# A change to a kernel

A Trainium2 kernel in Tile for eight cores. Each change is traced through the code before it is run; then its result is given, and at the end why.

## The inputs

From the reference program:

~~~python
D_MODEL = 1024
BATCH = 1
SEQ = 1024
DEPTH = 2
CTX_LEN = 256
GRID_W = 64
N_MIXERS = 2
EPS = 1e-6
FN_EXPAND = 2
FN_WIDTH = FN_EXPAND * D_MODEL
FN_GROUPS = 8
FN_GROUP_DIM = FN_WIDTH // FN_GROUPS
DN_HEADS = 8
DN_DK = 128
DN_DV = 256
DN_QK_WIDTH = DN_HEADS * DN_DK
DN_V_WIDTH = DN_HEADS * DN_DV
DN_QKV_WIDTH = 2 * DN_QK_WIDTH + DN_V_WIDTH
DN_PROJ_WIDTH = DN_QKV_WIDTH + DN_V_WIDTH + 4 * DN_HEADS
DN_CONV = 3
DN_CHUNK = 64
N_FOURIER_LAYERS = (DEPTH + 1) // 2
N_DELTA_LAYERS = DEPTH // 2
kernel_name = "hybrid_fourier_gdn_prefix_backbone"
_drawn_inputs = setup_float32
def setup_float32(seed: int = 0) -> dict:
    key = jax.random.key(0)
    ks = jax.random.split(key, 20)
    f32 = jnp.float32
    D = D_MODEL
    nrm = lambda k, shape, s: jax.random.normal(k, shape, f32) * s
    log_dt = jax.random.uniform(ks[15], (N_DELTA_LAYERS, 2, DN_HEADS), f32,
                                math.log(1e-3), math.log(1e-1))
    dt = jnp.exp(log_dt)
    return {
        "x": nrm(ks[0], (BATCH, SEQ, D), 1.0),
        "c": nrm(ks[1], (BATCH, D), 1.0),
        "ctx": nrm(ks[2], (BATCH, CTX_LEN, D), 1.0),
        "c_ctx": nrm(ks[3], (D,), 1.0),
        "mod_w": nrm(ks[4], (DEPTH, D, 3 * D), 0.5 * D ** -0.5),
        "mod_b": nrm(ks[5], (DEPTH, 3 * D), 0.01),
        "norm_g": 1.0 + nrm(ks[6], (DEPTH, D), 0.01),
        "final_g": 1.0 + nrm(ks[7], (D,), 0.01),
        "fn_w_in": nrm(ks[8], (N_FOURIER_LAYERS, D, 2 * FN_WIDTH), D ** -0.5),
        "fn_w_grp": nrm(ks[9], (N_FOURIER_LAYERS, FN_GROUPS, FN_GROUP_DIM, FN_GROUP_DIM), FN_GROUP_DIM ** -0.5),
        "fn_w_out": nrm(ks[10], (N_FOURIER_LAYERS, FN_WIDTH, D), FN_WIDTH ** -0.5),
        "dn_w_in": nrm(ks[11], (N_DELTA_LAYERS, D, DN_PROJ_WIDTH), D ** -0.5),
        "dn_conv": nrm(ks[12], (N_DELTA_LAYERS, DN_CONV, DN_CONV, DN_QKV_WIDTH), 1.0 / DN_CONV),
        "dn_a_log": jnp.log(jax.random.uniform(ks[13], (N_DELTA_LAYERS, 2, DN_HEADS), f32, 1.0, 16.0)),
        "dn_dt_bias": dt + jnp.log(-jnp.expm1(-dt)),
        "dn_norm_g": 1.0 + nrm(ks[14], (N_DELTA_LAYERS, DN_DV), 0.01),
        "dn_w_out": nrm(ks[16], (N_DELTA_LAYERS, DN_V_WIDTH, D), DN_V_WIDTH ** -0.5),
    }
def setup_float32(seed=0):
    import zlib
    import numpy as np
    out = dict(_drawn_inputs(seed))
    spreads = {}
    factors = {'ctx': 29.168,
     'c_ctx': 29.956,
     'mod_b': 5.865,
     'norm_g': 8.0,
     'final_g': 34.193,
     'dn_norm_g': 59.831}
    for name, (base, spread) in spreads.items():
        noise = np.random.default_rng([zlib.crc32(name.encode()), seed]).standard_normal(out[name].shape)
        drawn = base * np.exp(spread * noise) if base else spread * noise
        out[name] = __import__('jax').numpy.asarray(drawn.astype(out[name].dtype))
    for name, factor in factors.items():
        out[name] = (out[name] * factor).astype(out[name].dtype)
    return out
def setup_inputs():
    return {k: jnp.asarray(v).astype(jnp.bfloat16) for k, v in setup_float32(0).items()}
~~~

## The kernel

This version passes the check below. Parts that the changes do not touch are left out, as marked.

~~~python
import itertools
from contextlib import ExitStack
import ml_dtypes
import numpy as np
import concourse.bass as bass
from concourse.replica_groups import PhysicalAddress, get_dma_mask_from_physical, logical_to_physical_core_id
from concourse import mybir
from concourse.kernels.custom_comms.mesh import (
    tile_mesh_allgather_device as allgather,
    tile_mesh_alltoall_device as alltoall,
)
F32 = mybir.dt.float32
BF = mybir.dt.bfloat16
# ... lines 14 to 17 left out
GROUPS = [list(range(8))]
EPS = 1e-6
# ... lines 20 to 28 left out
def constants():
# ... lines 30 to 32 left out
    le = (i[:, None] <= i[None]).astype(np.float64)
    ge = (i[:, None] >= i[None]).astype(np.float64)
    eye = np.eye(128)
    one = np.ones((128, 128))
# ... lines 37 to 48 left out
    ev = 2 * np.pi * ((l * 2 * a) % 1024) / 1024
# ... lines 50 to 57 left out
class Evac:
# ... lines 59 to 69 left out
    def copy(self, out, in_, n, scale=None, eng=None):
        if self.pick(n, eng) == "a":
            if scale is None:
                self.scalar.copy(out, in_)
            else:
                self.scalar.activation(out, in_, AF.Copy, scale=scale)
        elif scale is None:
            self.vector.tensor_copy(out, in_)
        else:
            self.vector.tensor_scalar(out, in_, scale, None, op0=ALU.mult)
# ... lines 80 to 84 left out
class Tables:
    def __init__(self, tc, scalar):
        self.tc, self.scalar, self.cur, self.users = tc, scalar, None, []
    def after(self, ins, name):
        self.tc.add_manual_dep(
            ins, name, mybir.DependencyInfo(mybir.DependencyClass.NoSync, mybir.DependencyReason.DATA), reason="table")
    def load(self, name):
        p = self.scalar.preload_act_table_set(name)
        for u in self.users:
            self.after(p.ins, u)
        self.cur, self.users = p.ins.name, []
# ... lines 96 to 111 left out
def kernel(tc, ins, outs):
    nc = tc.nc
    pid = nc.sync.partition_id()
    P, T, V, S = nc.gpsimd, InOrder(tc, nc.tensor), InOrder(tc, nc.vector), InOrder(tc, nc.scalar)
    ev = Evac(S, V)
    tb = Tables(tc, S)
    load = nc.sync.dma_start
# ... lines 119 to 123 left out
    with ExitStack() as stack:
        cst = stack.enter_context(tc.sbuf_pool(name="cst", bufs=1))
        ps = stack.enter_context(tc.psum_pool(name="ps", bufs=8))
        def bank(dt=F32, tag="b"):
            return ps.tile([128, 512 if dt == F32 else 1024], dt, name=tag, tag=tag, bufs=4)
        cb = cst.tile([128, cb_np.shape[1]], BF, name="cb")
        identf = cst.tile([128, 128], F32, name="identf")[:]
# ... lines 131 to 138 left out
        V.memset(eps_t[:], EPS)
        eps = eps_t[:, 0:1]
        tb.load(LOGEXP)
        def rsqrt(out, in_, tmp, scale):
            tb.act(tmp, in_, AF.Ln, scale=scale, bias=eps)
            tb.act(out, tmp, AF.Exp, scale=-0.5)
# ... lines 145 to 151 left out
        l0 = tc.sbuf_pool(name="l0", bufs=1)
# ... lines 153 to 160 left out
        hT = p0.tile([128, 8, 160], F32, name="hT")
# ... lines 162 to 168 left out
        load(out=cb[:, 0:128], in_=cb_d[:, 0:128])
        load(out=xs[:, 0, :], in_=ins["x"][0, bass.ds(pid * 128, 128), :])
        load(out=xs[0:32, 1, :], in_=ins["ctx"][0, bass.ds(pid * 32, 32), :])
        S.dma_start(out=vrow[0:8, :], in_=ins["c"][0].rearrange("(r p) -> r p", p=128))
        S.dma_start(out=vrow[8:16, :], in_=ins["c_ctx"][:].rearrange("(r p) -> r p", p=128))
        S.dma_start(out=vrow[16:32, :], in_=ins["norm_g"][:, :].rearrange("l (r p) -> (l r) p", p=128))
        S.dma_start(out=vrow[32:38, :], in_=ins["mod_b"][:, :].rearrange("l (r p) -> (l r) p", p=128))
        mw = [p0.tile([128, 8, 384], BF, name="mw")] * 2
        load(out=mw[0][:], in_=ins["mod_w"][0].rearrange("(k p) n -> p k n", p=128))
        w0 = p0.tile([128, 8, 2, 256], BF, name="w0")
        wi = ins["fn_w_in"][0].rearrange("(k p) n -> p k n", p=128)
        load(out=w0[:, :, 0, :], in_=wi[:, :, bass.ds(pid * 256, 256)])
        load(out=w0[:, :, 1, :], in_=wi[:, :, bass.ds(pid * 256 + 2048, 256)])
# ... lines 182 to 184 left out
        def behind(d, first, why):
            for x in d:
                tc.add_manual_dep(x.ins, first.name, mybir.DependencyInfo(
                    mybir.DependencyClass.Sync, mybir.DependencyReason.DATA), reason=why)
        def more_loads(first):
            d = []
            d.append(load(out=dfc[:], in_=dfc_d[:, :, :, :]))
            d.append(load(out=wg[:], in_=ins["fn_w_grp"][0, 0].rearrange("(k p) n -> p k n", p=128)))
            d.append(load(out=cb[:, 128:], in_=cb_d[:, 128:]))
            d.append(load(out=dft[:].rearrange("p l a b c -> p l (a b c)"), in_=dft_d[:, :, :]))
            d.append(load(out=mw[1][:], in_=ins["mod_w"][1].rearrange("(k p) n -> p k n", p=128)))
            wo = ins["fn_w_out"][0].rearrange("(r m p) n -> p r m n", p=128, m=2)
            for mt in range(2):
                for q in range(2):
                    d.append(load(out=wo0[:, 4 * q:4 * q + 4, mt, :], in_=wo[:, 4 * q:4 * q + 4, mt, :]))
            d += [
                load(out=wab[:], in_=wd[:, :, 6144:6176]),
                load(out=al[:, 0:2], in_=ins["dn_a_log"][0, :, 0].partition_broadcast(128)),
                load(out=al[:, 2:4], in_=ins["dn_dt_bias"][0, :, 0].partition_broadcast(128)),
                load(out=crow[0:9, :], in_=cw[:, bass.ds(pid * 128 + 1024, 128)]),
                load(out=w1[:, :, 0:128], in_=wd[:, :, bass.ds(pid * 128 + 1024, 128)]),
                load(out=w1[:, :, 128:256], in_=wd[:, :, bass.ds(pid * 128, 128)]),
                load(out=w1[:, :, 256:512], in_=wd[:, :, bass.ds(pid * 256 + 2048, 256)]),
                load(out=w1[:, :, 512:768], in_=wd[:, :, bass.ds(pid * 256 + 4096, 256)]),
            ]
            for ct, col in enumerate((pid * 128, pid * 256 + 2048, pid * 256 + 2176)):
                for j in range(4):
                    d.append(load(out=crow2[12 * ct + 3 * j:12 * ct + 3 * j + 3, :].rearrange("y (x c) -> y x c", x=3),
                                  in_=ins["dn_conv"][0][:, :, bass.ds(col + 32 * j, 32)]))
            behind(d, first, 'behind the gather')
            P.tensor_copy(identf, ident)
            P.memset(wb[:], 0.0)
            P.tensor_copy(wb[:, 128:160], ident[0:32, 0:32])
        w1 = cst.tile([128, 8, 768], BF, name="w1")
        wab = cst.tile([128, 8, 32], BF, name="wab")
        crow = p0.tile([9, 128], BF, name="crow")
# ... lines 221 to 238 stand in the diff
        nT = [p0.tile([128, 8, 2, 160], BF, name=f"nT{j}") for j in range(4)]
        sct = cst.tile([128, 16], BF, name="sct")
        vT = cst.tile([128, 38], F32, name="vT")
        ms = [cst.tile([128, 6], F32, name=f"ms{l}") for l in range(2)]
        def modulation(l):
            mb = bank()
            for t in range(3):
# ... lines 246 to 248 left out
            V.tensor_tensor(ms[l][:].rearrange("p (t c) -> p t c", c=2), mb[:, 0:6].rearrange("p (t c) -> p t c", c=2),
                            vT[:, 32 + 3 * l:35 + 3 * l].unsqueeze(2).to_broadcast([128, 3, 2]), op=ALU.add)
        def modulation_in(l):
            m = moda[l][:].rearrange("p r (t c) -> p (r t) c", c=2)
            for cnd in range(2):
                V.scalar_tensor_tensor(scl[l][:, cnd, :], m[:, 8:16, cnd], 1.0, vT[:, 16 + 8 * l:24 + 8 * l],
                                       op0=ALU.add, op1=ALU.mult)
# ... lines 256 to 260 left out
        with tc.collective(replica_groups=GROUPS, shared_outs=[t[:] for t in nT] + [moda[0][:]], sems=5) as cc:
            V.memset(ss[:], 1.0)
            S.activation(junk[:, 0, 0:512], xs[:, 0, 0:512], AF.Square, accum_out=ss[:, 0:1])
            V.scalar_tensor_tensor(junk[:, 1, 0:512], xs[:, 0, 512:1024], 1.0, xs[:, 0, 512:1024], op0=ALU.mult, op1=ALU.mult,
                                   accum_out=ss[:, 1:2])
            S.activation(junk[0:32, 0, 512:1024], xs[0:32, 1, 0:512], AF.Square, accum_out=ss[0:32, 2:3])
            V.scalar_tensor_tensor(junk[0:32, 1, 512:1024], xs[0:32, 1, 512:1024], 1.0, xs[0:32, 1, 512:1024], op0=ALU.mult,
                                   op1=ALU.mult, accum_out=ss[0:32, 3:4])
            V.tensor_tensor(ss[:, 4:6], ss[:, 0:4:2], ss[:, 1:4:2], op=ALU.add)
            rsqrt(ss[:, 6:8], ss[:, 4:6], ss[:, 4:6], 1.0 / 1024)
            for h in range(2):
                V.tensor_scalar(xn[:, 0, h * 512:(h + 1) * 512], xs[:, 0, h * 512:(h + 1) * 512], ss[:, 6:7], None, op0=ALU.mult)
                V.tensor_scalar(xn[0:32, 1, h * 512:(h + 1) * 512], xs[0:32, 1, h * 512:(h + 1) * 512], ss[0:32, 7:8], None, op0=ALU.mult)
            n0 = p0.tile([128, 8, 160], BF, name="n0")
            inc = []
            def send_n(j):
                tp = bank(BF)
                for k in range(2):
                    kk = 2 * j + k
                    T.transpose(tp[:, k * 160:k * 160 + 128], xn[:, 0, kk * 128:(kk + 1) * 128], ident)
                    T.transpose(tp[:, k * 160 + 128:k * 160 + 160], xn[0:32, 1, kk * 128:(kk + 1) * 128], ident[0:32, 0:32])
                ev.copy(n0[:, 2 * j:2 * j + 2, :].rearrange("p k t -> p (k t)"), tp[:, 0:320], 320, eng="ad"[j % 2])
                inc.append(cc.remote_dma_broadcast_einops(
                    nT[j][:].rearrange("p r k t -> p r (k t)"), n0[:, 2 * j:2 * j + 2, :].rearrange("p k t -> p (k t)"),
                    remote_sem=cc.sems[j], repeat="R p f -> S p R f"))
# ... lines 286 to 288 left out
            tb.load(SILU)
            tb.act(sct[:], vT[:, 0:16], AF.Silu)
            send_n(0)
            modulation(0)
            incm = cc.remote_dma_broadcast_einops(moda[0][:], ms[0][:], remote_sem=cc.sems[4], repeat="R p f -> S p R f")
            for j in range(1, 4):
                send_n(j)
            trigger = nc.cur_bb.bb.instructions[-1]
            cc.wait_inc(cc.sems[0], inc[0], acquire=[nT[0][:]])
            cc.wait_inc(cc.sems[4], incm, acquire=[moda[0][:]])
            for j in range(1, 4):
                cc.wait_inc(cc.sems[j], inc[j], acquire=[nT[j][:]])
# ... lines 301 to 304 left out
        for uz in range(2):
            for cnd in range(2):
                for k in range(8):
                    if uz and k % 2:
                        S.activation(ws[cnd][:, k, uz, :], w0[:, k, uz, :], AF.Copy, scale=scl[0][:, cnd, k:k + 1])
                    else:
                        V.tensor_scalar(ws[cnd][:, k, uz, :], w0[:, k, uz, :], scl[0][:, cnd, k:k + 1], None, op0=ALU.mult)
        bi = cst.tile([128, 2, 2, 2], F32, name="bi")
        def bias(uz, tag):
# ... lines 314 to 320 left out
            V.tensor_tensor(bi[:, uz, :, :], bi[:, uz, :, :], hl[:, :, 1, :], op=ALU.add)
# ... lines 322 to 335 left out
        for mt in range(2):
            ev.shift(u0[:, mt, :], ub[mt, 0][:], bi[:, 0, mt, 0:1], 512, eng="a")
            for pm_, op in ((0, ALU.add), (1, ALU.subtract)):
                V.scalar_tensor_tensor(uf[:, mt, pm_, :], ub[mt, 1][:], bi[:, 0, mt, 0:1], u0[:, mt, :], op0=ALU.add, op1=op)
# ... lines 340 to 376 left out
        def dft_ctx(mt):
            altb = bank()
            cbk = bank()
            for cs in range(2):
                for lt in range(2):
                    T.matmul(cbk[:, cs * 128:cs * 128 + 128],
                             lhsT=Ac[:, lt, cs * 256 + mt * 128:cs * 256 + (mt + 1) * 128],
                             rhs=dft[:, lt, cs, 0, 0:256:2], start=lt == 0, stop=lt == 1)
# ... lines 385 to 388 left out
            S.copy(qc[:, mt, :], cbk[:, 128:256])
            V.tensor_tensor(f[:, mt, 1024:1152], cbk[:, 0:128], qc[:, mt, :], op=ALU.subtract)
            V.tensor_tensor(f[:, mt, 1279:1152:-1], cbk[:, 1:128], qc[:, mt, 1:128], op=ALU.add)
            V.tensor_copy(f[:, mt, 1152:1153], altb[:, 1:2])
            V.tensor_copy(f[:, mt, 512:513], altb[:, 0:1])
            V.tensor_tensor(fz[mt][:, :, 128:160], f[:, mt, 1024:1280].rearrange("p (s t) -> p s t", s=8),
                            sz[:, mt, 1024:1280].rearrange("p (s t) -> p s t", s=8), op=ALU.mult)
        def dft_lat(mt):
            qb, pb = bank(), bank()
            for (dst, cs) in ((qb, 1), (pb, 0)):
                for par in range(2):
                    for lt in range(4):
                        T.matmul(dst[:, par * 256:(par + 1) * 256],
                                 lhsT=A[:, lt, par, cs * 256 + mt * 128:cs * 256 + (mt + 1) * 128],
                                 rhs=dft[:, lt, cs, par, :], start=lt == 0, stop=lt == 3)
            S.copy(qs[:, mt, :], qb[:])
# ... lines 405 to 407 left out
            V.tensor_tensor(f[:, mt, 1022:512:-2], pb[:, 1:256], qs[:, mt, 1:256], op=ALU.add)
            V.tensor_tensor(f[:, mt, 1023:512:-2], pb[:, 256:512], qs[:, mt, 256:512], op=ALU.add)
            for a in (0, 4):
                V.tensor_tensor(fz[mt][:, a:a + 4, 0:128], f[:, mt, 128 * a:128 * a + 512].rearrange("p (s t) -> p s t", t=128),
                                sz[:, mt, 128 * a:128 * a + 512].rearrange("p (s t) -> p s t", t=128), op=ALU.mult)
        modulation(1)
        allgather(tc, moda[1][:], ms[1][:], "R p f -> S p R f", replica_groups=GROUPS)
        with tc.collective(replica_groups=GROUPS, shared_outs=[fa[0][:], fa[1][:]], sems=2) as cc:
            incs = []
            for mt in range(2):
                dft_ctx(mt)
                dft_lat(mt)
                incs.append(cc.remote_dma_broadcast_einops(fa[mt][:], fz[mt][:], remote_sem=cc.sems[mt],
                                                           rearrange="R P S F -> S P R F"))
                if mt == 0:
# ... lines 423 to 425 left out
                    tb.load(LOGEXP)
# ... lines 427 to 434 left out
                    for i in range(9):
                        V.tensor_scalar(dg[:, i, :], ident, taps[:, i:i + 1], None, op0=ALU.mult)
                    V.tensor_tensor(sw[:], eye32[0:96, :].unsqueeze(1).to_broadcast([96, 36, 32]),
                                    taps[0:96, 16:52].unsqueeze(2).to_broadcast([96, 36, 32]), op=ALU.mult)
                    for k in range(8):
# ... lines 440 to 442 left out
                        ev.copy(xT[:, k, :], tp[:, 0:160], 160, eng="a")
            for mt in range(2):
                cc.wait_inc(cc.sems[mt], incs[mt], acquire=[fa[mt][:]])
        m1 = modulation_in(1)
        shb1 = split_shift(m1, "shb1")
        hs = xT
        ob = [bank(tag="b" if k < 4 else "f") for k in range(8)]
        for mt in range(2):
            for k in ((4, 5, 6, 7, 0, 1, 2, 3), range(8))[mt]:
# ... lines 452 to 454 left out
                if mt:
                    for cnd, a, e in ((0, 0, 128), (1, 128, 160)):
                        V.scalar_tensor_tensor(hT[:, k, a:e], ob[k][:, a:e], m0[:, 16 + k, cnd:cnd + 1], xT[:, k, a:e],
                                               op0=ALU.mult, op1=ALU.add)
                    S.activation(sq[:, k, :], hT[:, k, :], AF.Square)
                    S.activation(hs[:, k, 0:128], hT[:, k, 0:128], AF.Copy, scale=scl[1][:, 0, k:k + 1])
                    V.tensor_scalar(hs[:, k, 128:160], hT[:, k, 128:160], scl[1][:, 1, k:k + 1], None, op0=ALU.mult)
        ssb = bank()
        T.strict = True
# ... lines 464 to 472 left out
        rsqrt(rsb[:], ssb[:, 0:160], lnb[:], 1.0 / 1024)
        rs_ins = nc.cur_bb.bb.instructions[-1].name
# ... lines 475 to 478 left out
                         start=k == 0, stop=k == 7)
        for j in range(4):
            held = V.tensor_tensor(nsend[:, 2 * j:2 * j + 2, :], hs[:, 2 * j:2 * j + 2, :],
                                   rsb[:].unsqueeze(1).to_broadcast([128, 2, 160]), op=ALU.mult).ins.name
        last_n = held
        hl = b[:, 0:24].rearrange("p (m h c) -> p m h c", m=6, h=2)
# ... lines 485 to 494 stand in the diff
        b = bank()
        for (r, c, t) in ((128, 0, 0), (32, 32, 128)):
            for k in range(8):
                T.matmul(b[0:r, c:c + 32], lhsT=nsend[:, k, t:t + r], rhs=wab[:, k, :], start=k == 0, stop=False)
            T.matmul(b[0:r, c:c + 32], lhsT=sel2[:, c // 32, 0:r], rhs=bab[:], start=False, stop=True)
        V.tensor_copy(abs_[:, :, 0:4], b[:, 0:32].rearrange("p (x h) -> p h x", h=8))
        held = V.tensor_copy(abs_[0:32, :, 4:8], b[0:32, 32:64].rearrange("p (x h) -> p h x", h=8)).ins.name
        bz = cst.tile([1, 256], BF, name="bz")
        T.strict = False
        l0.__exit__(None, None, None)
        p1 = stack.enter_context(tc.sbuf_pool(name="l1", bufs=1, reuse_waits="tile"))
        lm = tc.sbuf_pool(name="lm", bufs=1, reuse_waits="tile")
        pm = lm.__enter__()
# ... lines 508 to 514 stand in the diff
                    remote_sem=cc.sems[j], repeat="R p f -> S p R f")
            incs = [gather(0), gather(1)]
# ... lines 517 to 527 stand in the diff
        V.tensor_copy(ea[:, 2:4], al[:, 2:4])
        tb.act(ea[:, 0:2], al[:, 0:2], AF.Exp)
        pad = pc.tile([128, 2, 1446], BF, name="pad")
        stk = pc.tile([96, 4, 1444], BF, name="stk")
        plat = [pad[:, a, 0:1188].rearrange("p (r c) -> p r c", c=66) for a in range(2)]
        for a in range(2):
            for r in (0, 17):
# ... lines 535 to 543 left out
        for i_ in (P.memset(xb[:], 0.0),
                   P.tensor_copy(Tn[:].rearrange("p a b c -> p (a b) c"), ident.unsqueeze(1).to_broadcast([128, 20, 128])),
                   P.tensor_copy(Tt[:].rearrange("p a b c -> p (a b) c"), ident.unsqueeze(1).to_broadcast([128, 20, 128]))):
            tb.after(i_.ins, trigger.name)
        def rhs_tok(k, blk):
            if blk < 2:
                return nA[k // 2][:, 4 * blk:4 * blk + 4, k % 2, 0:128]
            return nA[k // 2][:, :, k % 2, 128:160]
# ... lines 552 to 554 left out
        def project_out(b, ct, blk, eng):
            if blk < 2:
                ev.shift(plat[ct % 2][:, 1 + 8 * blk:9 + 8 * blk, 1:65], b[:].rearrange("p (r c) -> p r c", c=64),
                         bk[:, ct, 0:1], 512, eng=eng)
            else:
                ev.shift(pad[:, ct % 2, 1189:1445], b[:, 0:256], bk[:, ct, 1:2], 256, eng=eng)
        def stack3(ct):
            n = 1186 if ct == 1 else 1444
            for dx in range(3):
                for j in range(4):
                    load(out=stk[32 * dx:32 * dx + 32, j, 0:n], in_=pad[32 * j:32 * j + 32, ct % 2, dx:dx + n])
        def conv(ct):
            bs = {blk: bank(tag="f") for blk in ((0, 1) if ct == 1 else (2, 0, 1))}
            for blk, b in bs.items():
                if ct == 0:
                    for tap in range(9) if blk < 2 else range(3, 6):
                        dy, dx = tap // 3, tap % 3
                        rhs = plat[0][:, 8 * blk + dy:8 * blk + dy + 8, dx:dx + 64] if blk < 2 else pad[:, 0, 1188 + dx:1444 + dx]
                        T.matmul(b[:, 0:512 if blk < 2 else 256], lhsT=dg[:, tap, :], rhs=rhs, start=tap == (0 if blk < 2 else 3),
                                 stop=tap == (8 if blk < 2 else 5))
                else:
                    for dy in range(3) if blk < 2 else (1,):
                        for j in range(4):
                            if blk < 2:
                                rhs = stk[:, j, (8 * blk + dy) * 66:(8 * blk + dy + 8) * 66].rearrange("p (r c) -> p r c", c=66)[:, :, 0:64]
                            else:
                                rhs = stk[:, j, 1188:1444]
                            T.matmul(b[32 * j:32 * j + 32, 0:512 if blk < 2 else 256], lhsT=sw[:, 12 * (ct - 1) + 3 * j + dy, :],
                                     rhs=rhs, start=dy == (0 if blk < 2 else 1), stop=dy == (2 if blk < 2 else 1),
                                     tile_position=(0, 32 * j))
            yield 1800 if ct == 1 else 2150
            for blk, b in bs.items():
                n, o = (512, 256 + 512 * blk) if blk < 2 else (256, 0)
                tb.act(kq[:, ct, o:o + n], b[:, 0:n], AF.Silu)
                yield 600
        def run(g):
            for _ in g:
                pass
        def weave(main, fill, ratio):
            owed = 0.0
            for cost in main:
                owed += cost * ratio
                while owed > 0:
                    c = next(fill, None)
# ... lines 599 to 609 left out
        T.strict = True
# ... lines 611 to 615 left out
        V.tensor_copy(ac[:, 0, :, :], abr[0:32, :, 4:8])
        V.tensor_tensor(ac[:, 1, :, :], abr[0:32, :, 4:8], ac[:, 0, :, :], op=ALU.subtract)
# ... lines 618 to 624 left out
        V.tensor_copy(ab[:, 2:10, :], abr[:, :, 0:4])
# ... lines 626 to 645 left out
        def decay(gs, tag="f"):
            for (n0, n, d) in gs:
# ... lines 648 to 656 left out
                cs = cg[:, d, chunk[d][n0]:chunk[d][n0] + n] if chunk[d][n0 + 1] > chunk[d][n0] else None
                for a, m in ([(0, n)] if cs is not None else [(0, 2), (2, 2)] if n0 == 0 else [(0, n)]):
                    c0 = chunk[d][n0 + a]
# ... lines 660 to 695 left out
        ssk = cst.tile([128, 20], F32, name="ssk")
# ... lines 697 to 706 left out
        for c0, c1 in ((0, 2), (2, 6), (6, 10)):
# ... lines 708 to 714 left out
        T.strict = False
# ... lines 716 to 738 left out
        def key_grams():
# ... lines 740 to 742 left out
            at = {}
# ... lines 744 to 770 left out
        def query_norms():
            for c in (2, 6):
                squares(1, c, c + 4)
                yield 200
            norms(1, 2, "f")
            yield 200
# ... lines 777 to 787 left out
        def key_norms():
            I32 = mybir.dt.int32
            V.tensor_scalar(tn_[:].bitcast(I32), ssk[:, 0:10].bitcast(I32), 1, None, op0=ALU.arith_shift_right)
            V.tensor_scalar(y0[:].bitcast(I32), tn_[:].bitcast(I32), -1, 0x5F3759DF, op0=ALU.mult, op1=ALU.add)
            yield 0
            for _ in range(3):
                V.tensor_tensor(tn_[:], y0[:], y0[:], op=ALU.mult)
                yield 0
                V.tensor_tensor(tn_[:], tn_[:], ssk[:, 0:10], op=ALU.mult)
                yield 0
                V.tensor_scalar(tn_[:], tn_[:], -0.5, 1.5, op0=ALU.mult, op1=ALU.add)
                yield 0
                V.tensor_tensor(y0[:], y0[:], tn_[:], op=ALU.mult)
                yield 0
            V.scalar_tensor_tensor(nk[:], y0[:], -1.0, ssk[:, 0:10], op0=ALU.mult, op1=ALU.mult)
# ... lines 803 to 806 left out
        def mask(up, lv, n):
            return mk[:, up, lv, :].rearrange("p (b s) -> p b s", s=1 << lv).unsqueeze(1).to_broadcast([128, n, 64 >> lv, 1 << lv])
        def half(b, o, n, lv):
            return b[:, o:o + n * 64].rearrange("p (c b s) -> p c b s", c=n, s=1 << lv)
        def solve_level(g, lv):
# ... lines 812 to 818 left out
            if lv == 0:
                V.copy_predicated(sel(tn, 0, d), mask(d, 0, n), half(b, 0, n, 0))
                V.copy_predicated(sel(tt, 0, 1 - d), mask(1 - d, 0, n), sel(apk[:, d, n0:n0 + n, 0, :], 0, 1 - d))
                return
            S.copy(sel(x, lv, d), half(b, 0, n, lv))
# ... lines 824 to 827 left out
            if lv < 6:
# ... lines 829 to 831 left out
                V.copy_predicated(sel(tn, lv, d), mask(d, lv, n), half(y, 0, n, lv))
                V.copy_predicated(sel(tt, lv, 1 - d), mask(1 - d, lv, n), half(y, 256, n, lv))
            else:
                r, q = (64, 0) if d == 0 else (0, 64)
                ev.copy(tn[r:r + 64, :, q:q + 64], y[r:r + 64, 0:n * 64].rearrange("p (c i) -> p c i", c=n), n * 64)
            yield n * 70
        def solve(slots):
            for slot in slots:
                act = []
                for g in range(6):
                    lv = slot - 2 * (g // 2)
                    if 0 <= lv < 7:
                        act.append(solve_level(g, lv))
                while act:
                    live = []
                    for a in act:
                        if slot == 1:
                            advance(4)
                        c = next(a, None)
                        if c is not None:
                            live.append(a)
# ... lines 853 to 855 left out
        def tokens(ct):
            for c0, c1 in parts[ct:]:
                b = bank(BF, "f")
                for c in range(c0, c1):
                    T.transpose(b[:, (c - c0) * 128:(c - c0 + 1) * 128], kq[:, ct, c * 128:(c + 1) * 128], ident)
                dst = tok[:, c0:c1, :] if ct == 0 else qtok[:, c0 - 2:c1 - 2, :]
                S.copy(dst.rearrange("p a b -> p (a b)"), b[:, 0:128 * (c1 - c0)])
                yield 264
        def scaled_keys():
            for n_ in range(10):
                for d in range(2):
                    c = chunk[d][n_]
                    P.tensor_scalar(apk[:, d, n_, 2, :], tok[:, c, :], kcs[:, d, c:c + 1], None, op0=ALU.mult)
                    P.tensor_scalar(ek[:, d, n_, :], tok[:, c, :], ex[:, d, 0, c:c + 1], None, op0=ALU.mult)
        def value_tokens():
            for c0, c1 in parts:
                b = bank(BF, "f")
                for c in range(c0, c1):
                    for j in range(2):
                        o = (c - c0) * 256 + j * 128
                        T.transpose(b[:, o:o + 128], kq[:, 2 + j, c * 128:(c + 1) * 128], ident)
                    if c % 2:
                        yield 264
                for c in range(c0, c1):
                    ev.copy(vn[:, c, :], b[:, (c - c0) * 256:(c - c0 + 1) * 256], 256, scale=nk[:, c:c + 1], eng="ad"[c % 2])
                    yield 200
        def gating(rs):
            for r in rs:
                b = bank(tag="f")
                for k in range(8):
                    T.matmul(b[:, 0:256], lhsT=nA[k // 2][:, r, k % 2, 0:128], rhs=w1[:, k, 512:768], start=k == 0, stop=False)
                    if k == 3:
                        yield 525
                T.matmul(b[:, 0:256], lhsT=ones[0:1, :], rhs=bz[0:1, :], start=False, stop=True)
# ... lines 890 to 903 stand in the diff
            scaled_keys()
# ... lines 905 to 911 stand in the diff
                    yield cost
                    next(small, None)
                    if i >= skip and n:
                        yield next(v)
                        next(small, None)
                        n -= 1
                for _ in range(n):
                    yield next(v)
                    next(small, None)
            yield from beside(conv(1), 1, v1, 4)
            stack3(2)
            yield from beside(query_grams(), 0, v1, 2)
            for _ in small:
                pass
            small = query_decay()
            yield from beside(tokens(1), 0, z, 2)
# ... lines 928 to 944 stand in the diff
        wo1 = [pb.tile([128, 11, 1024], BF, name="wo1a"), p1.tile([128, 5, 1024], BF, name="wo1b")]
        wl = [load(out=wo1[1][:], in_=ins["dn_w_out"][0, 11 * 128:, :].rearrange("(k p) n -> p k n", p=128)),
              load(out=wo1[0][:], in_=ins["dn_w_out"][0, 0:11 * 128, :].rearrange("(k p) n -> p k n", p=128))]
        behind(wl, last[0], "behind the exchanges")
        hg = p1.tile([128, 2, 10, 256], BF, name="hg")
        nm = p1.tile([128, 2, 10, 256], BF, name="nm")
        st = p1.tile([128, 2, 10, 256], BF, name="st")
        sso = cst.tile([128, 8], F32, name="sso")
# ... lines 953 to 961 stand in the diff
            for d in range(2):
                T.matmul(b[:, 256 * d + o:256 * d + 256], lhsT=Tn[:, d, n_, :],
                         rhs=apk[:, d, n_, 1 + o // 128:3, :].rearrange("p a b -> p (a b)"), start=True, stop=True)
            ev.copy(hg[:, :, n_, o:256], b[:].rearrange("p (d x) -> p d x", d=2)[:, :, o:256], 512 - 2 * o)
        def op_nm(n_):
            o = 0 if n_ >= 2 else 128
            b = bank(tag="f")
# ... lines 969 to 974 left out
            ev.copy(nm[:, :, n_, o:256], b[:].rearrange("p (d x) -> p d x", d=2)[:, :, o:256], 512 - 2 * o)
        def op_state(n_, d):
# ... lines 977 to 981 left out
            ev.copy(st[:, d, n_, :], b[:, 0:256], 256, eng="a" if d else "d")
        ys = {}
        last_yt = [None]
        def op_out(r):
# ... lines 986 to 993 left out
            S.activation(oj[:], b[:, 0:256], AF.Square, accum_out=sso[:, r:r + 1])
            tb.act(so[:, r:r + 1], sso[:, r:r + 1], AF.Ln, scale=1.0 / 256, bias=bo[:, r:r + 1])
            tb.act(fo[:, r:r + 1], so[:, r:r + 1], AF.Exp, scale=-0.5)
            ys[r] = pm.tile([128, 256], BF, name="y", tag="y", bufs=4)
            V.scalar_tensor_tensor(ys[r][:], b[:, 0:256], fo[:, r:r + 1], zg[:, r, :], op0=ALU.mult, op1=ALU.mult)
        def op_yt(r):
# ... lines 1000 to 1006 stand in the diff
                if i < 10:
                    op_hg(i)
                    yield 262
                if 1 <= i < 11:
                    op_nm(i - 1)
                    yield 520
                if 2 <= i < 11:
                    for d in range(2):
                        op_state(i - 2, d)
                        yield 218
                for r in outs_at.get(i - 2, ()):
                    op_out(r)
                    yield 436
                for r in outs_at.get(i - 3, ()):
                    op_yt(r)
                    yield 112
        def mixed(a, b):
            a, b, owed = iter(a), iter(b), 0.0
            for cost in a:
                yield cost
                owed += cost
                while owed > 0:
                    c = next(b, None)
                    if c is None:
                        break
# ... lines 1032 to 1088 stand in the diff
~~~

## The check

Each version is built for the chip and then run in the instruction-level simulator with its race detector on. The run must end, and the outputs must be finite and agree with the reference within bounds. A version can fail by a data race, a semaphore race, a deadlock, NaN or inf, wrong values, a read of memory that it has not written, or a refusal by the build. The simulator fills memory that was never written with NaN and refuses most reads of bytes that still belong to an earlier tile. Tile gives a tile its slot at its first write; tiles of one tag take their slots in the order in which the code first writes them, while other ready work may be reordered; a deadlock over slots is found when the kernel is built. The race detector takes semaphore waits and drains, with what follows from them, as order. Queue order serves between TensorE's matmuls and transposes, except in the row-tile case below; on another engine it does not order a compute instruction's write after an earlier compute instruction's read, whatever the distance. It also counts as data races, when nothing orders them, two engines on one PSUM bank and 32-partition quadrant, reads included; two matmuls from different row tiles of one tiling mode into one bank and quadrant; and two Pool instructions in which different Q7 cores both read or both write the same 16 partitions, the cores being counted from each operand's start partition. A wait on an engine's compute instruction covers its earlier compute instructions. Most reads of SBUF or PSUM bytes last written under another tensor's name are refused, padding included.

## Change 1, to the kernel above

~~~diff
--- before.py
+++ after.py
@@ -221,18 +221,20 @@
         crow2 = p0.tile([36, 96], BF, name="crow2")
         al = cst.tile([128, 4], BF, name="al")
         ng = cst.tile([128, 256], BF, name="ng")
-        fg = cst.tile([128, 1024], BF, name="fg")
+        fg = cst.tile([128, 512], BF, name="fg")
+        fold = cst.tile([128, 128], F32, name="fold")
         wd = ins["dn_w_in"][0].rearrange("(k p) n -> p k n", p=128)
         cw = ins["dn_conv"][0].rearrange("a b n -> (a b) n")
         def late_loads(first):
             d = [
                 load(out=mk[:], in_=mk_d[:, :, :, :]),
                 load(out=ng[:], in_=ins["dn_norm_g"][0].partition_broadcast(128)),
-                load(out=fg[:], in_=ins["final_g"][:].partition_broadcast(128)),
+                load(out=fg[0:64, :], in_=ins["final_g"][0:512].partition_broadcast(64)),
+                load(out=fg[64:128, :], in_=ins["final_g"][512:1024].partition_broadcast(64)),
             ]
             behind(d, first, 'behind the exchange')
-        htok = cst.tile([128, 1024], F32, name="htok")
-        gtr = cst.tile([128, 1024], F32, name="gtr")
+        hx = cst.tile([128, 8, 8, 16], F32, name="hx")
+        hr = cst.tile([128, 8, 8, 16], F32, name="hr")
         moda = [cst.tile([128, 8, 6], F32, name=f"moda{l}") for l in range(2)]
         scl = [cst.tile([128, 2, 8], F32, name=f"scl{l}") for l in range(2)]
         nsend = cst.tile([128, 8, 160], BF, name="nsend")
@@ -485,10 +487,8 @@
         tb.after(V.tensor_copy(bk[:], hl[:, :, 0, :]).ins, last_n)
         V.tensor_tensor(bk[:], bk[:], hl[:, :, 1, :], op=ALU.add)
         for h in range(2):
-            b = bank(tag="f")
-            for k in range(4):
-                T.transpose(b[:, k * 128:(k + 1) * 128], hT[:, 4 * h + k, 0:128], identf)
-            tb.after(S.copy(htok[:, h * 512:(h + 1) * 512], b[:]).ins, rs_ins)
+            tb.after(S.copy(hx[:, :, 4 * h:4 * h + 4, :].rearrange("p s k t -> p k s t"),
+                            hT[:, 4 * h:4 * h + 4, 0:128].rearrange("p k (s t) -> p k s t", s=8)).ins, rs_ins)
         abs_ = cst.tile([128, 8, 8], F32, name="abs_")
         abr = cst.tile([128, 8, 8], F32, name="abr")
         V.memset(abs_[:], 0.0)
@@ -508,7 +508,7 @@
         pa = stack.enter_context(tc.sbuf_pool(name="la", bufs=1, side="right", reuse_waits="tile"))
         lc = tc.sbuf_pool(name="lc", bufs=1, side="right", reuse_waits="tile")
         nA = [pa.tile([128, 8, 2, 160], BF, name=f"nA{j}") for j in range(4)]
-        with tc.collective(replica_groups=GROUPS, shared_outs=[t[:] for t in nA] + [abr[:]], sems=5) as cc:
+        with tc.collective(replica_groups=GROUPS, shared_outs=[t[:] for t in nA] + [abr[:], hr[:]], sems=6) as cc:
             def gather(j):
                 return cc.remote_dma_broadcast_einops(
                     nA[j][:].rearrange("p r k t -> p r (k t)"), nsend[:, 2 * j:2 * j + 2, :].rearrange("p k t -> p (k t)"),
@@ -517,11 +517,14 @@
             inca = cc.remote_dma_broadcast_einops(abr[:], abs_[:], remote_sem=cc.sems[4], rearrange="R P S F -> S P R F")
             incs += [gather(j) for j in range(2, 4)]
             trigger = nc.cur_bb.bb.instructions[-1]
+            inch = cc.remote_dma_broadcast_einops(hr[:].rearrange("p s k t -> p s (k t)"), hx[:].rearrange("p s k t -> p s (k t)"),
+                                                  remote_sem=cc.sems[5], rearrange="R P S F -> S P R F")
             for j in range(2):
                 cc.wait_inc(cc.sems[j], incs[j], acquire=[nA[j][:]])
             cc.wait_inc(cc.sems[4], inca, acquire=[abr[:]])
             for j in range(2, 4):
                 cc.wait_inc(cc.sems[j], incs[j], acquire=[nA[j][:]])
+            cc.wait_inc(cc.sems[5], inch, acquire=[hr[:]])
         late_loads(trigger)
         pc = lc.__enter__()
         ea = cst.tile([128, 4], F32, name="ea")
@@ -890,14 +893,6 @@
                 tb.act(zg[:, r, :], b[:, 0:256], AF.Silu)
                 V.tensor_tensor(zg[:, r, :], zg[:, r, :], ng[:], op=ALU.mult)
                 yield 600
-        def gate_row():
-            for h in range(2):
-                b = bank(tag="f")
-                for k in range(4):
-                    T.matmul(b[:, k * 128:(k + 1) * 128], lhsT=m1[:, 16 + 4 * h + k, 0:1].to_broadcast([128, 128]), rhs=identf,
-                             start=True, stop=True)
-                    yield 260
-                S.copy(gtr[:, h * 512:(h + 1) * 512], b[:])
         last = [None]
         def early():
             yield from tokens(0)
@@ -905,7 +900,7 @@
             advance(99)
             v1 = itertools.chain(*(v_job(3, blk, "f", "a") for blk in (2, 0, 1)))
             yield from v_job(2, 1, "f", "a")
-            z = gating((3, 4, 2, 5))
+            z = gating((3, 4, 2, 5, 1, 6))
             small = key_norms()
             def beside(g, skip, v, n):
                 for i, cost in enumerate(g):
@@ -928,17 +923,16 @@
             yield from beside(conv(2), 1, z, 2)
             stack3(3)
             last[0] = nc.cur_bb.bb.instructions[-1]
-            yield from beside(gate_row(), 0, z, 4)
-            yield from conv(3)
-            yield from beside(value_tokens(), 0, z, 0)
+            for _ in range(4):
+                yield next(z)
+                next(small, None)
+            yield from beside(conv(3), 1, z, 2)
+            yield from beside(value_tokens(), 1, z, 2)
             for _ in small:
                 pass
-            yield from query_norms()
         fill = early()
         weave(solve(range(2)), fill, 5.0)
         weave(solve(range(2, 9)), fill, 2.4)
-        left = list(fill)
-        print("left", sum(left))
         run(fill)
         lc.__exit__(None, None, None)
         pb = stack.enter_context(tc.sbuf_pool(name="lb", bufs=1, side="right", reuse_waits="tile"))
@@ -953,9 +947,10 @@
         so = cst.tile([128, 8], F32, name="so")
         fo = cst.tile([128, 8], F32, name="fo")
         bo = cst.tile([128, 8], F32, name="bo")
-        V.tensor_scalar(bo[:], ssk[:, 12:20], 128 * EPS, None, op0=ALU.mult)
         oj = cst.tile([128, 256], BF, name="oj")
-        yT = p1.tile([128, 8, 2, 128], BF, name="yT")
+        halves = [(2, 3, 4, 5), (0, 1, 6, 7)]
+        yT = [p1.tile([128, 8, 2, 4, 16], BF, name=f"yT{e}") for e in range(2)]
+        ya = [p1.tile([128, 8, 2, 64], BF, name="ya0")]
         def op_hg(n_):
             o = 0 if n_ >= 2 else 128
             b = bank(tag="f")
@@ -1000,7 +995,11 @@
             yb = bank(BF, "f")
             for j in range(2):
                 last_yt[0] = T.transpose(yb[:, j * 128:(j + 1) * 128], ys[r][:, j * 128:(j + 1) * 128], ident).ins.name
-            ev.copy(yT[:, r, :, :].rearrange("p a b -> p (a b)"), yb[:, 0:256], 256)
+            e = 0 if r in halves[0] else 1
+            ev.copy(yT[e][:, :, :, halves[e].index(r), :], yb[:, 0:256].rearrange("p (j s t) -> p s j t", j=2, s=8), 256)
+        def exchange(e):
+            alltoall(tc, ya[e][:].rearrange("p s j t -> p s (j t)"), yT[e][:].rearrange("p s j r t -> p s (j r t)"),
+                     replica_groups=GROUPS)
         outs_at = {6: (3, 4), 7: (2, 5), 8: (1, 6), 9: (0, 7)}
         def operators(steps):
             for i in steps:
@@ -1032,57 +1031,92 @@
                     yield c
                     owed -= c
             yield from b
-        fill = gating((1, 6, 0, 7))
+        def rest():
+            yield from query_norms()
+            V.tensor_scalar(bo[:], ssk[:, 12:20], 128 * EPS, None, op0=ALU.mult)
+            yield from gating((0, 7))
+        fill = rest()
         weave(mixed(solve(range(9, 11)), operators(range(8))), fill, 0.6)
         run(fill)
         tb.load(LOGEXP)
-        run(operators(range(8, 16)))
+        run(operators(range(8, 11)))
+        exchange(0)
+        run(operators(range(11, 12)))
+        gt = nA[0][:].rearrange("p a b c -> p (a b c)")[:, 0:1024].bitcast(F32)
+        res = hx[:].rearrange("p a b c -> p (a b c)").rearrange("p (e n) -> p e n", e=2)
+        P.tensor_tensor(fold[:].rearrange("p (a b) -> p a b", a=2), identf[:, 0:64].unsqueeze(1).to_broadcast([128, 2, 64]),
+                        identf[:, 64:128].unsqueeze(1).to_broadcast([128, 2, 64]), op=ALU.add)
+        def spread(b, lhsT):
+            for k in range(4):
+                for fh in range(2):
+                    T.matmul(b[64 * fh:64 * fh + 64, k * 128:(k + 1) * 128], lhsT=lhsT(4 * fh + k), rhs=identf,
+                             start=True, stop=True, tile_position=(0, 64 * fh))
+        b = bank(tag="f")
+        spread(b, lambda k: m1[:, 16 + k, 0:1].to_broadcast([128, 64]))
+        S.copy(gt, b[:])
+        hv = hr[:].rearrange("p (a b) k t -> p a b k t", b=2)
+        for e, hs_ in enumerate((hv[:, 1:3], hv[:, 0:4:3])):
+            b = bank(tag="f")
+            spread(b, lambda k: hs_[:, :, :, k, :])
+            S.copy(res[:, e, :], b[:])
+        run(operators(range(12, 16)))
+        lm.__exit__(None, None, None)
+        pe = stack.enter_context(tc.sbuf_pool(name="le", bufs=1, reuse_waits="tile"))
+        ya.append(pe.tile([128, 8, 2, 64], BF, name="ya1"))
+        exchange(1)
+        h2 = pe.tile([128, 2, 512], F32, name="h2")
+        hf = pe.tile([128, 2, 512], F32, name="hf")
+        jf = pe.tile([128, 2, 512], BF, name="jf")
+        ssf = cst.tile([128, 8], F32, name="ssf")
+        fin = [pe.tile([128, 512], BF, name=f"fin{e}") for e in range(2)]
+        every = pe.tile([128, 8, 2, 512], BF, name="every")
+        tb.after(P.memset(every[:], 0.0).ins, nc.cur_bb.bb.instructions[-1].name)
+        def out_proj(e, c0, c1):
+            b = bank()
+            for kk in range(16):
+                for fh in range(2):
+                    T.matmul(b[64 * fh:64 * fh + 64, 0:c1 - c0], lhsT=ya[e][:, kk // 2, kk % 2, :],
+                             rhs=wo1[kk // 11][:, kk % 11, 512 * fh + c0:512 * fh + c1], start=kk == 0, stop=kk == 15,
+                             tile_position=(0, 64 * fh))
+            return b
+        def residual(e, b, c0, c1, at):
+            V.tensor_tensor(h2[:, e, c0:c1], b[:, 0:c1 - c0], gt[:, c0:c1], op=ALU.mult)
+            V.tensor_tensor(h2[:, e, c0:c1], h2[:, e, c0:c1], res[:, e, c0:c1], op=ALU.add)
+            S.activation(jf[:, e, c0:c1], h2[:, e, c0:c1], AF.Square, accum_out=ssf[:, at:at + 1])
+            V.tensor_tensor(hf[:, e, c0:c1], h2[:, e, c0:c1], fg[:, c0:c1], op=ALU.mult)
+        def final_norm(e, at):
+            b = bank()
+            for i, a in enumerate(at):
+                T.matmul(b[:, 0:1], lhsT=fold[:], rhs=ssf[:, a:a + 1], start=i == 0, stop=i == len(at) - 1)
+            rsqrt(ssf[:, 6 + e:7 + e], b[:, 0:1], ssf[:, 4 + e:5 + e], 1.0 / 1024)
+            V.tensor_scalar(fin[e][:, 0:256], hf[:, e, 0:256], ssf[:, 6 + e:7 + e], None, op0=ALU.mult)
+            S.activation(fin[e][:, 256:512], hf[:, e, 256:512], AF.Copy, scale=ssf[:, 6 + e:7 + e])
+        b0 = out_proj(0, 0, 512)
+        residual(0, b0, 0, 512, 0)
+        b1 = out_proj(1, 0, 256)
+        final_norm(0, (0,))
+        b2 = out_proj(1, 256, 512)
+        residual(1, b1, 0, 256, 1)
+        residual(1, b2, 256, 512, 2)
+        final_norm(1, (1, 2))
         for e in (T, V, S):
             e.strict = False
-        lm.__exit__(None, None, None)
-        pe = stack.enter_context(tc.sbuf_pool(name="le", bufs=1, reuse_waits="tile"))
-        ya = pe.tile([128, 8, 256], BF, name="ya")
-        alltoall(tc, ya[:], yT[:].rearrange("p s m t -> p s (m t)"), replica_groups=GROUPS)
-        h2 = pe.tile([128, 1024], F32, name="h2")
-        hf = pe.tile([128, 1024], F32, name="hf")
-        jf = pe.tile([128, 1024], BF, name="jf")
-        ssf = cst.tile([128, 8], F32, name="ssf")
-        for h in range(4):
-            cs = slice(h * 256, (h + 1) * 256)
-            b = bank()
-            for kk in range(16):
-                T.matmul(b[:, 0:256], lhsT=ya[:, kk // 2, (kk % 2) * 128:(kk % 2 + 1) * 128], rhs=wo1[kk // 11][:, kk % 11, cs],
-                         start=kk == 0, stop=kk == 15)
-            V.tensor_tensor(h2[:, cs], b[:, 0:256], gtr[:, cs], op=ALU.mult)
-            V.tensor_tensor(h2[:, cs], h2[:, cs], htok[:, cs], op=ALU.add)
-            S.activation(jf[:, cs], h2[:, cs], AF.Square, accum_out=ssf[:, h:h + 1])
-            V.tensor_tensor(hf[:, cs], h2[:, cs], fg[:, cs], op=ALU.mult)
-        V.tensor_reduce(ssf[:, 4:5], ssf[:, 0:4], axis=mybir.AxisListType.X, op=ALU.add)
-        rsqrt(ssf[:, 6:7], ssf[:, 4:5], ssf[:, 5:6], 1.0 / 1024)
-        fin = pe.tile([128, 1024], BF, name="fin")
-        every = pe.tile([128, 8, 1024], BF, name="every")
-        P.memset(every[:], 0.0)
-        with tc.collective(replica_groups=GROUPS, shared_outs=[every[:]], sems=4) as cc:
-            for h in range(4):
-                cs = slice(h * 256, (h + 1) * 256)
-                if h % 2:
-                    S.activation(fin[:, cs], hf[:, cs], AF.Copy, scale=ssf[:, 6:7])
-                else:
-                    V.tensor_scalar(fin[:, cs], hf[:, cs], ssf[:, 6:7], None, op0=ALU.mult)
+        with tc.collective(replica_groups=GROUPS, shared_outs=[every[:]], sems=2) as cc:
             for arm in tc.SwitchCoreId([mybir.EngineType.Pool], n=128):
                 first = arm.logical - arm.logical % 8
                 phys = [logical_to_physical_core_id(first + r) for r in range(8)]
                 to = PhysicalAddress.from_phys(phys[0])
                 mask = [get_dma_mask_from_physical(p, phys[0]) for p in phys]
                 me = arm.logical % 8
-                for h in range(4):
-                    cs = slice(h * 256, (h + 1) * 256)
-                    cc.remote_dma(every[:, me, cs], fin[:, cs], remote_sem=cc.sems[h], pid=to.pnc, routing_id=to.rid,
+                for e in range(2):
+                    cc.remote_dma(every[:, me, e, :], fin[e][:], remote_sem=cc.sems[e], pid=to.pnc, routing_id=to.rid,
                                   dma_engine_mask=mask[me])
                 if me == 0:
-                    for h in range(4):
-                        cs = slice(h * 256, (h + 1) * 256)
-                        cc.wait_inc(cc.sems[h], sum(m.bit_count() for m in mask), acquire=[every[:, :, cs]])
-        for h in range(4):
-            cs = slice(h * 256, (h + 1) * 256)
-            nc.sync.dma_start(out=outs[0][0][:, cs].rearrange("(r p) n -> p r n", p=128), in_=every[:, :, cs])
+                    for e in range(2):
+                        cc.wait_inc(cc.sems[e], sum(m.bit_count() for m in mask), acquire=[every[:, :, e, :]])
+        rows = outs[0][0].rearrange("(r s t) n -> r t s n", r=8, s=8)
+        for e in range(2):
+            for fh in range(2):
+                for i, r in enumerate(halves[e]):
+                    p = 64 * fh + 16 * i
+                    (nc.sync if fh else nc.scalar).dma_start(out=rows[r, :, :, 512 * fh:512 * fh + 512], in_=every[p:p + 16, :, e, :])
~~~

### Trace

1. Hunks in order.
 - Hunk 1: `fg` becomes [128, 512] with two half loads; `fold` is added; `htok`, `gtr` become `hx`, `hr` (F32, 4 KiB each).
 - Hunk 2: the `hT` transposes become two ScalarE copies into `hx`.
 - Hunk 3: the collective gets `sems=6`, an `hr` output, a send and a wait.
 - Hunk 4: `gate_row` is removed.
 - Hunk 5: `z` covers six rows, consumption is rearranged, and `query_norms` leaves `early`.
 - Hunk 6: `bo`'s write moves; `yT` and `ya` split by halves.
 - Hunk 7: `op_yt` writes per-half layouts; `exchange` is added.
 - Hunk 8: `rest`, early exchange, `gt`/`res` spread, column-tiled projection, `fold` norm, 2-semaphore gather, 16 output DMAs.

2. Token layout. `hx[p,s,k,t]` takes `hT[p,k,16s+t]`. "R P S F -> S P R F" gives core S `hr[p,r,k,t]`, token 128r+16S+t. `op_yt` splits `yb` as `(j s t)`, so `yT[e][p,s,j,i,t]` is token 16s+t of row block `halves[e][i]`. After the alltoall, `ya[e][p,head,j,16i+t]` holds the same tokens. `hv[:, 1:3]` with b=2 names r = 2,3,4,5, equal to `halves[0]`; `hv[:, 0:4:3]` names 0,1,6,7, equal to `halves[1]`. Output `rows[r, :, :, ...]` is [16, 8, 512] against `every[p:p+16, :, e, :]` at p = 64fh+16i. All agree.

3. Feature layout. Partition half fh holds features 512fh to 512fh+511. `spread` puts `lhsT(4 * fh + k)` at columns 128k, so `gt` is `m1[c,16+4fh+k]`; the residual has the same index. `wo1[..., 512*fh+c0:512*fh+c1]` and the two `final_g` halves match.

4. Could the column tiles spoil accumulation? For kk=0..15 two 64-column tiles at (0,0) and (0,64) write partitions 0-63 and 64-127 of one bank. The Trainium skill's PSUM page makes zero regions per bank and quadrant, so the second `start` does not clear the first's bits. Both are row tile 0, so the row-tile conflict does not arise. In `spread` each matmul is start and stop; a clear drops bits, not data.

5. Generator counts. `gating` yields twice per row: 525 at k==3, and 600. Six rows give 12. Consumption: 2 with tokens(1), 2 with conv(2), 4 in the loop, 2 with conv(3), 2 with value_tokens, total 12. No bare `next(z)` exhausts. `rest` finishes rows 0 and 7, so every `zg` row is written. Old count 2+2+4+0=8 for four rows confirms the yield count.

6. Is `exchange(0)` early? `outs_at.get(i - 3)` calls `op_yt` for 3,4 at i=9 and 2,5 at i=10. `operators(range(8, 11))` ends at i=10, so `yT[0]` is complete. Rows 1,6 come at i=11 and 0,7 at i=12, before `exchange(1)`. `op_out` first runs at i=8, after `run(fill)` has produced `bo`.

7. Does `query_norms` now read a closed pool? It runs after `lc.__exit__`. Shown tiles of `pc` are `pad` and `stk`, neither named in `query_norms`. Where `kq` and the scratch of `squares` live is left out, so this stays an exposure, not a finding. `ssk` is in `cst`.

8. Is reuse of `nA[0]` and `hx` safe? `gt` is 1024 bf16 of `nA[0]` viewed as 512 F32, written after all gating is traced; the tile keeps its name, and Tile orders the write after the matmul reads. `res` overwrites `hx`, whose outgoing DMA is a traced read; Tile records write-after-read on that tile. Incoming `wait_inc` alone would not prove the send finished, but the tracked DMA read does not depend on that semaphore. `hr` is waited through `acquire=[hr[:]]`.

9. The norm. `fold[p,m]` is 1 where p and m agree modulo 64, so its matmul sums both feature halves of a token into both partitions. For e=1, columns 1 and 2 accumulate in one group with start on the first. `rsqrt` uses columns 4+e and 6+e; no overlap with 0..2. `P.tensor_tensor` reads `identf` twice in SBUF from partition 0, legal on GpSimd.

10. Slots and in-order engines. Tag "b" in the tail takes b0, b1, norm 0, b2, norm 1: the fifth waits for b0, freed by `residual(0, ...)`, earlier on V. T's norm-0 matmul waits for S's square of half 0, which needs only b0. No cycle appears. Tag "f" banks in `spread` are each drained by `S.copy`.

11. `tb.after(P.memset(every[:], 0.0).ins, nc.cur_bb.bb.instructions[-1].name)`. Python evaluates the memset first, so `instructions[-1]` is likely the memset itself, and the NoSync edge would be from it to itself. Could this lock the scheduler? `rs_ins` and `trigger` show the list grows as instructions are traced, so the self-edge is plausible. Whether the builder drops it or treats it as an unmet predecessor is not printed, and the Trainium skill does not say. It orders no data: the memset's real order comes from slot release and from the collective's shared output. A stall here is possible, not established.

12. Space. `cst`: −1024 for `fg`, +512 for `fold`. `p1`: `yT` stays 4096 bytes, `ya0` adds 2048. `le` loses 2048 because only `ya1` sits there. Growth of 1536 bytes outside `le` is small, and the total cannot be formed.

13. Final gather. Each semaphore receives one DMA from each core, so `sum(m.bit_count() for m in mask)` is still right with two semaphores. Each slice `every[:, :, e, :]` is acquired before its output DMAs; other cores send out the zeros of the memset. The 16 output DMAs write disjoint row and column blocks.

14. Operand forms. `hs_[:, :, :, k, :]` is [128, 2, 2, 16], 64 stationary columns with at most three free dims, within the four-dim pattern of the Trainium skill's SBUF page. The ScalarE copies into `hx` have three free dims too. The PSUM read in `op_yt` has s, j, t as three.

15. Weighing. Index maps, counts, zero regions and waits all close. The riskiest new access is the overwrite of `hx` by `S.copy(res[:, e, :], b[:])`, closed by the tracked read of the `hx` send. Residual exposures are the self-edge of step 11 (build deadlock) and the unseen home of `squares`' tiles. Neither is shown by a printed line to fail, so the forecast is a pass with moderate confidence.

Verdict before the run: it passes the check (chance of passing: 64 in 100).

### Result

The version was refused by the build.

~~~text
AssertionError: matmul: the stationary operand (lhsT) lowers to [[1024, 128], [128, 4], [1, 16]], which must be a [K, M] pattern with exactly one free dimension (got 3 dims including the partition dim); slice or rearrange lhsT so its free dims merge (the compiler back end: "RHS AP can only have one free dimension")
~~~

## Trying a fix

The message gives the stationary operand of a matmul as [[1024, 128], [128, 4], [1, 16]]. Its 1024 is the partition step of `hr`, 8*8*16 elements. Fixing k in `hs_[:, :, :, k, :]` leaves four row blocks 128 elements apart, each a run of 16 tokens. The dims of 4 and 16 cannot merge, because 128 is not 16. This is the first pass, over `hv[:, 1:3]`. The second, `hv[:, 0:4:3]`, has a gap between its pairs as well. Hunk 8's `lambda k: hs_[:, :, :, k, :]` set it off, and step 14 wrongly allowed several free dims. With `spread` left as it is, the repair must supply the 64 tokens of each feature block as one free dim. A k-major `hr` would not suffice, since rows 0, 1, 6, 7 would still have a gap. Hence four copies pack `hr` into `nA[1]`, whose readers are already traced. The other printed stationary operands of the change have one free dim.

~~~diff
--- before.py
+++ after.py
@@ -1056,7 +1056,11 @@
         S.copy(gt, b[:])
         hv = hr[:].rearrange("p (a b) k t -> p a b k t", b=2)
-        for e, hs_ in enumerate((hv[:, 1:3], hv[:, 0:4:3])):
+        hp = nA[1][:].rearrange("p a b c -> p (a b c)")[:, 0:2048].bitcast(F32).rearrange("p (e k t) -> p e k t", e=2, k=8)
+        for e, qs_ in enumerate(((1, 2), (0, 3))):
+            for i, q in enumerate(qs_):
+                V.tensor_copy(hp[:, e, :, 32 * i:32 * i + 32].rearrange("p k (b t) -> p k b t", b=2),
+                              hv[:, q].rearrange("p b k t -> p k b t"))
             b = bank(tag="f")
-            spread(b, lambda k: hs_[:, :, :, k, :])
+            spread(b, lambda k: hp[:, e, k, :])
             S.copy(res[:, e, :], b[:])
         run(operators(range(12, 16)))
~~~

Each stationary operand becomes 64 adjacent F32 values, in the token order 16i+t that `ya` uses. `nA[1]` holds 2560 bf16 per partition and 2048 are taken, so no space is added; each copy has three free dims. Tile orders the copies after the gating matmuls on `nA[1]` and before `spread`. The remaining risk lies in code the build had not reached: the self-edge of the `every` memset, the pool totals, and races in the tail. Chance of passing: 60 in 100.

The patched version passed the check.

The run confirms that the build accepts the packed operand and the space, and that values and races pass in the simulator; the patched version was not run on a chip. It cures the fault and undoes no part of the change. It gives up reading `hr` directly: four VectorE copies stand between `hr` and `spread`, and they wait for the last gating reads of `nA[1]`. No other printed place needs mending. The `lambda` line stands in the tenth hunk of the printed diff; "Hunk 8" follows the grouped list of step 1.

## Why change 1 failed

The deciding rule is the message's own: without `perf_mode=DoubleRow`, the stationary operand of a matmul is a [K, M] pattern with exactly one free dimension, so any further free dims have to merge into one. A total of 64 columns does not meet that.

Before the change, the `hT` features were turned to tokens by `T.transpose(b[:, k * 128:(k + 1) * 128], hT[:, 4 * h + k, 0:128], identf)`, over 128 adjacent elements. In the new code `m1[:, 16 + k, 0:1].to_broadcast([128, 64])` is one free dim with step 0, so the first call of `spread` was legal.

On a chip. The build refuses this version, so no program exists and nothing reaches a chip.

The trace in hindsight. Step 14 went wrong: "[128, 2, 2, 16], 64 stationary columns with at most three free dims, within the four-dim pattern of the Trainium skill's SBUF page". It took that page's general operand layout as the limit for every operand, and did not ask whether the stationary operand is narrower. It also did not lower the slice to strides. Step 2 had the indices right and stopped at which tokens they name. Step 15 built on step 14: it named the overwrite of `hx` as the riskiest new access and left this operand out of its exposures.

The printed code shows the contrast. Among the other printed matmul operands, patterns with several free dims stand only in `rhs`, such as `plat[0][:, 8 * blk + dy:8 * blk + dy + 8, dx:dx + 64]`, while each other printed `lhsT` has a single free dim, as in `nA[k // 2][:, r, k % 2, 0:128]`.

The exposures of steps 7 and 11 were not faults for the check: the patched version keeps the `tb.after(P.memset(every[:], 0.0).ins, ...)` line and the late `query_norms` unchanged. The 1536 bytes of step 12 recount correctly, and the patch adds no tile.

To carry over. When a change feeds a matmul's `lhsT` from a multi-dim slice, without `perf_mode=DoubleRow`, write out its [step, count] pairs and check that the free dims merge into one; a pattern that is legal for `rhs` or an elementwise operand does not show that it is legal there.
